# A change to a kernel

A Trainium2 kernel in Tile. Each change is traced through the code before it is run; then its result is given, and at the end why.

## The reference

~~~python
import numpy as np
def setup_inputs():
    batch, n_heads, seq_t, seq_s, channels = 8, 12, 512, 512, 64
    return {
        "x": np.random.randn(batch, n_heads, seq_t, channels).astype(np.float32),
        "y": np.random.randn(batch, n_heads, seq_s, channels).astype(np.float32),
    }
def reference(x: np.ndarray, y: np.ndarray) -> np.ndarray:
    return np.einsum('bhtc,bhsc->bhts', x, y).astype(np.float32)
import numpy as _np_drawn
_drawn = setup_inputs
def setup_inputs():
    _np_drawn.random.seed(105514959)
    return _drawn()
~~~

## The kernel

This version passes the check below.

~~~python
from contextlib import ExitStack
import concourse.bass as bass
import concourse.tile as tile
from concourse import bass_utils, mybir
from concourse._compat import with_exitstack
@with_exitstack
def kernel_body(
    ctx: ExitStack,
    tc: tile.TileContext,
    x: bass.AP,
    y: bass.AP,
    out: bass.AP,
):
    nc = tc.nc
    B, H, T, C = x.shape
    _, _, S, _ = y.shape
    P = 128
    G = 16
    Q = P // G
    R = T // Q
    NG = B * H // G
    NH = 2 * NG
    V = G // 4
    K = 8
    E = R // K
    D = 32
    SLOTS = 5
    TURNS = NH // 2
    SPLIT = V * NH - 2 * V + 1
    GROUP = 4
    MANY = 2
    BANKS = MANY * K + 2
    BEHIND = {SPLIT: range(3), SPLIT + 4: range(3, 5)}
    APART = ((32, 4, 0), (33, 4, 8), (52, 11, 16), (53, 11, 38))
    REST = 60
    TURN = 4 * V
    LANES = TURN // 2
    fp32 = mybir.dt.float32
    bf16 = mybir.dt.bfloat16
    u32 = mybir.dt.uint32
    COPY = mybir.ActivationFunctionType.Copy
    assert C == 2 * D and S == T and R == 2 * D and Q * V == D
    xv = x.rearrange("b h t c -> (b h t c)").rearrange("(g p n) -> g p n", p=P, n=R * C)
    yv = y.rearrange("b h t c -> (b h t c)").rearrange("(g p n) -> g p n", p=P, n=R * C)
    ov = out.rearrange("b h t s -> (b h t s)").rearrange(
        "(o u h q n) -> o h q u n", u=2, h=V, q=Q * E, n=K * S
    )
    wide = out.rearrange("b h t s -> (b h t s)").rearrange(
        "(o u g q n) -> o g q u n", u=2, g=V // 2, q=Q * E, n=2 * K * S
    )
    WIDE = [o for o in range(2 * V, V * NH) if o % (2 * V) >= 2 * V - 2]
    sb = ctx.enter_context(tc.tile_pool(name="sb", bufs=1))
    ps = ctx.enter_context(tc.tile_pool(name="ps", bufs=1, space=bass.MemoryType.PSUM))
    slot_row = sb.tile([P, SLOTS * K * S], fp32, name="slots")
    slots = [slot_row[:, i * K * S:(i + 1) * K * S] for i in range(SLOTS)]
    keep = sb.tile([P, (NG - 1) * R * D + (2 * NG - 1) * R // 2 * D], u32, name="keep")
    xks = [
        keep[:, i * R * D:(i + 1) * R * D].bitcast(bf16).rearrange("p (r c) -> p r c", c=C)
        for i in range(NG - 1)
    ]
    y_places = [
        keep[:, (2 * (NG - 1) + i) * R // 2 * D:(2 * (NG - 1) + i + 1) * R // 2 * D]
        for i in range(2 * NG - 1)
    ]
    ybs = [y_places[:NG - 1], y_places[NG - 1:]]
    x_wide = ybs[1][0].rearrange("p (k h w q) -> p k h w q", k=K, h=2, w=2)
    spare = sb.tile([P, 2, D], fp32, name="spare")
    xbs = [sb.tile([P, K * E * D], u32, name=f"xb{half}") for half in range(2)]
    xTs = [sb.tile([P, K * D * E], u32, name=f"xT{i}") for i in range(2)]
    yTs = [sb.tile([P, D * R // 2], u32, name=f"yT{i}") for i in range(2)]
    pms = [ps.tile([P, 4, S], fp32, name=f"pm{i}") for i in range(2)]
    engines = {"act": nc.scalar, "dve": nc.vector, "pool": nc.gpsimd, "pe": nc.tensor, "sp": nc.sync}
    sems, ticks, known, snaps, writer, readers = {}, {}, {e: {} for e in engines}, {}, {}, {}
    def need(name, points, known_by=None, held=None):
        best = {}
        for p, v in points:
            if known[name].get(p, 0) < v:
                best[p] = max(best.get(p, 0), v)
        for p, v in list(best.items()):
            if any(snaps[q, w].get(p, 0) >= v for q, w in best.items() if q != p):
                del best[p]
        if known_by is not None:
            assert all(p in dict(known_by) and v <= dict(known_by)[p] for p, v in best.items())
        for p, v in best.items():
            if held is not None:
                held.append((p, v))
            elif known_by is None:
                engines[name].wait_ge(sems[p], v)
            known[name][p] = v
            for q, w in snaps[p, v].items():
                known[name][q] = max(known[name].get(q, 0), w)
    lanes = {"act": ("act", *(f"ev{i}" for i in range(LANES))), "dve": ("dve", "tr")}
    def emit(name, make, reads=(), writes=(), dma=None, lane=None, known_by=None, held=None):
        points = [writer[r] for r in (*reads, *writes) if r in writer]
        points += [v for w in writes for v in readers.get(w, ())]
        if name == "pool" and name in ticks:
            points.append((name, ticks[name]))
        need(name, points, known_by, held)
        p, step = (lane or name, 1) if dma is None else (f"dma{dma}", 16)
        if p not in sems:
            sems[p] = tc.alloc_semaphore(p)
        if held is not None:
            held.append(make)
        elif make is not None:
            make().then_inc(sems[p], step)
        at = (p, ticks.get(p, 0) + step)
        ticks[p] = at[1]
        snaps[at] = {**known[name], p: at[1]}
        if dma is None:
            for q in lanes.get(name, (name,)):
                snaps[at][q] = ticks.get(q, 0)
        for r in reads:
            readers.setdefault(r, []).append(at)
        for w in writes:
            writer[w], readers[w] = at, []
    made_slots, loaded, held = [], {}, {}
    in_front = ["dve", "pool", "dve", "act"]
    def copy(name, dst, src, reads, writes):
        emit(
            name,
            lambda: nc.scalar.activation(dst, src, COPY)
            if name == "act"
            else engines[name].tensor_copy(dst, src),
            reads,
            writes,
        )
    def both(i):
        return [("slot", i, 0), ("slot", i, 1)]
    def slot():
        made_slots.append((len(made_slots) + 1) % SLOTS)
        return made_slots[-1]
    def load(n):
        i = loaded[n] = slot()
        emit(
            "sp",
            lambda: nc.sync.dma_start(slots[i], (yv if n % 2 else xv)[n // 2]),
            writes=both(i),
            dma=i,
        )
    def compress(n):
        i = loaded.pop(n)
        g = n // 2
        if n % 2 == 0:
            xk = g % (NG - 1)
            dst = xks[xk].rearrange("p r c -> p (r c)")
            copy("act", dst, slots[i], both(i), [("xk", xk)])
            return
        ys = slots[i].rearrange("p (r c) -> p r c", c=C)
        for half in range(2):
            b = g % (NG - 1 + half)
            yv2 = ybs[half][b].bitcast(bf16).rearrange("p (j c w) -> p j w c", j=R // 2, w=2)
            for ch in range(2):
                copy(
                    in_front[2 * half + ch],
                    yv2[ch * 64:(ch + 1) * 64],
                    ys[half * 64:(half + 1) * 64, :, ch * D:(ch + 1) * D].rearrange(
                        "p (j w) c -> p j w c", w=2
                    ),
                    both(i),
                    [("yb", half, b, ch)],
                )
    def mix(i, name, part):
        g, half = divmod(i, 2)
        ch, u = divmod(part, 2)
        lo = half * 64 + u * D
        xk = g % (NG - 1)
        xv2 = xbs[half].bitcast(bf16).rearrange("p (k e c u) -> p k e c u", k=K, e=E, u=2)
        copy(
            name,
            xv2[part * D:(part + 1) * D, :, :, :, u],
            xks[xk][lo:lo + D, :, ch * D:(ch + 1) * D].rearrange("p (e k) c -> p k e c", k=K),
            [("xk", xk)],
            [("xb", half, part)],
        )
    def transposes(i):
        g, half = divmod(i, 2)
        b = g % (NG - 1 + half)
        emit(
            "dve",
            lambda: nc.vector.transpose(
                xTs[half].rearrange("p (k r e) -> p k e r", k=K, e=E),
                xbs[half].rearrange("p (k e c) -> p k e c", k=K, e=E),
            ),
            [("xb", half, part) for part in range(4)],
            [("xT", half)],
        )
        emit(
            "dve",
            lambda: nc.vector.transpose(
                yTs[half].rearrange("p (r j) -> p j r", r=D),
                ybs[half][b].rearrange("p (j c) -> p j c", c=D),
            ),
            [("yb", half, b, ch) for ch in range(2)],
            [("yT", half)],
            lane=None if half and i > 1 else "tr",
        )
        if half and i > 1:
            emit(
                "dve",
                lambda: nc.vector.tensor_copy(
                    x_wide,
                    xTs[1].rearrange("p (k h q w) -> p k h w q", k=K, h=V, w=2)[:, :, V - 2:],
                ),
                [("xT", 1)],
                [("x_wide",)] + [("yb", 1, 0, ch) for ch in range(2)],
                lane="tr",
            )
    def products(o, k):
        i, half, pm = o // V, o // V % 2, k // 4
        emit("pe", None, [("xT", half), ("yT", half)] + [("x_wide",)] * (half and i > 1), [("pm", pm)],
             known_by=[(f"ev{(2 * o + pm - 2) % LANES}", i + 1), ("tr", i + 1)])
    def four(j, pm, wide):
        half, h = divmod(j, V)
        xT = xTs[half].bitcast(bf16).rearrange("p (k h m) -> p k h m", k=K, h=V)
        yT = yTs[half].bitcast(bf16)
        xw = ybs[1][0].bitcast(bf16).rearrange("p (k h w m) -> p k h w m", k=K, h=2, w=2)
        for b in range(4):
            if not wide:
                last = nc.tensor.matmul(
                    pms[pm][:, b, :], xT[:, 4 * pm + b, h, :], yT[:, h * S:(h + 1) * S],
                    start=True, stop=True,
                )
                continue
            for i in range(2):
                at = V - 2 + i
                last = nc.tensor.matmul(
                    pms[pm][i * 64:(i + 1) * 64, b, :], xw[:, 4 * pm + b, i, j % 2, :],
                    yT[:, at * S:(at + 1) * S],
                    start=True, stop=True,
                )
        return last
    def all_products():
        with nc.tensor.Fori(2, 2 * TURNS + 1, 2) as t:
            counts = nc.tensor.snap(t - 1), t
            def tile(j, wide=False):
                count = counts[j // V]
                if j % V == 0:
                    nc.tensor.wait_ge(sems["tr"], count)
                for pm in range(2):
                    nc.tensor.wait_ge(sems[f"ev{(2 * j + pm - 2) % LANES}"], count)
                    four(j, pm, wide).then_inc(sems["pe"], 1)
            for j in range(2 * V - 2):
                tile(j)
                for o in BEHIND:
                    if o % (2 * V) == j:
                        with nc.tensor.If(t == 2 * (o // (2 * V) + 1)):
                            for step in held[o]:
                                if callable(step):
                                    step().then_inc(sems["pe"], 1)
                                else:
                                    nc.tensor.wait_ge(sems[step[0]], step[1])
            for wide, turns in enumerate((t < 4, t > 2)):
                with nc.tensor.If(turns):
                    for j in range(2 * V - 2, 2 * V):
                        tile(j, bool(wide))
    kept = keep[:, :BANKS * S].bitcast(fp32)
    runs = kept[:, :MANY * K * S].rearrange("p (j n) -> p j n", j=MANY)
    picked = keep[:, 3 * NG * R // 2 * D:].bitcast(bf16)[:, :BANKS * 96].rearrange("p (b m) -> p b m", b=BANKS)
    def pick():
        half, h = divmod(SPLIT % (2 * V), V)
        xT = xTs[half].bitcast(bf16).rearrange("p (k h q u) -> p k h q u", k=K, h=V, u=2)[:, :, h, :, 0]
        under = [("yb", 1, b, ch) for b in range(NG - 3, NG - 1) for ch in range(2)]
        for at, (p, many, first) in enumerate(APART):
            emit(
                "dve",
                lambda: nc.vector.tensor_copy(
                    picked[:, :MANY * K, p:p + 4 * many - 3:4].rearrange("p (j k) e -> p j k e", j=MANY),
                    xT[:, :, first:first + MANY * many].rearrange("p k (j e) -> p j k e", j=MANY),
                ),
                [("xT", half)],
                [("picked", at)] + (under if at == 0 else []),
            )
        emit(
            "dve",
            lambda: nc.vector.tensor_copy(
                picked[:, MANY * K:, 32::4].rearrange("p b (r c) -> p b r c", c=4),
                xT[:, :, REST:].rearrange("p (c b) r -> p b r c", b=2),
            ),
            [("xT", half)],
            [("picked", len(APART))],
        )
    def pieces(o):
        half, h = divmod(SPLIT % (2 * V), V)
        yT = yTs[half].bitcast(bf16)
        held[o] = []
        for g in BEHIND[o]:
            pm = (g - BEHIND[o][0]) % 2
            banks = range(g * GROUP, min(BANKS, (g + 1) * GROUP))
            def make(banks=banks, pm=pm):
                for b, bank in enumerate(banks):
                    last = nc.tensor.matmul(
                        pms[pm][:96, b, :], picked[:, bank, :], yT[:, h * S:(h + 1) * S],
                        start=True, stop=True,
                    )
                return last
            emit(
                "pe", make, [("picked", at) for at in range(len(APART) + 1)] + [("yT", half)],
                [("pm", pm)], held=held[o],
            )
            copy(
                "act" if pm else "dve", kept[:96, banks[0] * S:(banks[-1] + 1) * S],
                pms[pm].rearrange("p j s -> p (j s)")[:96, :len(banks) * S],
                [("pm", pm)], [("xk", g)],
            )
        need("pe", [v for pm in range(2) for v in readers[("pm", pm)]], held=held[o])
    def step(at):
        to = spare[0:17:4, :, at * D // 2:(at + 1) * D // 2]
        emit(
            "pool",
            lambda: nc.gpsimd.dma_start(to, xv[0, 0:5].rearrange("p (a b c) -> p a b c", a=2, c=D)[:, :, 0, :D // 2]),
            dma="side",
        )
    def send():
        dst = ov[SPLIT // V, SPLIT % V][:, 0]
        for p, many, first in APART:
            name = "sp" if many == 4 else "pool"
            if first == APART[-1][2]:
                step(1)
            emit(
                name,
                lambda: engines[name].dma_start(
                    dst[first:first + MANY * many].rearrange("(j e) n -> e j n", j=MANY),
                    runs[p:p + 4 * many - 3:4],
                ),
                reads=[("xk", g) for g in range(NG - 1)],
                dma=made_slots[-1] if name == "sp" else "side",
            )
        emit(
            "sp",
            lambda: nc.sync.dma_start(
                dst[REST:].rearrange("r (c n) -> (r c) n", c=4), kept[32:93:4, MANY * K * S:]
            ),
            reads=[("xk", g) for g in range(NG - 1)],
            dma=made_slots[-1],
        )
    def store(o, s):
        i, h = divmod(o, V)
        to, src = ov[i, h], slots[s]
        if o in WIDE:
            second = o % 2
            to = wide[i, V // 2 - 1]
            if 0 < s + 1 - second < SLOTS:
                if second:
                    src = slot_row[:, (s - 1) * K * S:(s + 1) * K * S]
                    emit("sp", lambda: nc.sync.dma_start(to, src), reads=both(s - 1) + both(s), dma=s)
                return
            to = to[:, :, second * K * S:(second + 1) * K * S]
        if o == SPLIT:
            to, src = to[:, 1], src[1::2]
        emit("sp", lambda: nc.sync.dma_start(to, src), reads=both(s), dma=s)
    def result(o, s):
        for k in range(0, K, 4):
            pm = k // 4
            products(o, k)
            emit(
                "act",
                lambda: nc.scalar.activation(
                    slots[s][:, k * S:(k + 4) * S], pms[pm].rearrange("p j s -> p (j s)"), COPY
                ),
                [("pm", pm)],
                [("slot", s, pm)],
                lane=f"ev{(2 * o + pm) % LANES}",
            )
        if o < V * NH - 1:
            store(o, s)
    def prepare(i):
        if i < NH:
            transposes(i)
        if i + 1 < NH:
            for part in range(4):
                mix(i + 1, "dve", part)
    with tc.tile_critical(sync_engine=mybir.EngineType.Pool) as work:
        for at in (LANES - 2, LANES - 1):
            sems[f"ev{at}"] = tc.alloc_semaphore(f"ev{at}")
            ticks[f"ev{at}"] = 1
            nc.scalar.sem_inc(sems[f"ev{at}"], 1)
        for g in range(SLOTS):
            load(g)
        step(0)
        for half, name in enumerate(("dve", "pool")):
            emit(
                name,
                lambda: engines[name].memset(xbs[half], 0.0),
                writes=[("xb", half, part) for part in range(4)],
            )
        front = []
        for n in range(2 * NG):
            if n == 11:
                result(3, slot())
            compress(n)
            mix(n // 4, "pool", n % 4)
            if n == 4:
                transposes(0)
            if n < 5:
                load(n + SLOTS)
            elif n in (6, 8):
                load(n // 2 + 7)
            elif n < 10:
                front.append(slot())
            if n > 7 and n < 11:
                result(n - 8, front[n - 8])
            if n == 9:
                transposes(1)
        prepare(2)
        for o in range(V, V * NH):
            result(o, slot())
            if o in BEHIND:
                pieces(o)
            if o == max(BEHIND):
                send()
            if o % V == V - 1:
                prepare(o // V + 2)
            if o == SPLIT - V - 1:
                pick()
        all_products()
    with tc.tile_critical() as rest:
        need("dve", [(p, ticks[p]) for p in ("dmaside", *(f"dma{i}" for i in range(SLOTS)))])
    tc.add_manual_dep(
        rest, work.name,
        mybir.DependencyInfo(mybir.DependencyClass.NoSync, mybir.DependencyReason.DATA),
        reason="the transfers are awaited behind the work",
    )
    last = nc.sync.dma_start(wide[NH - 1, V // 2 - 1][:, :, K * S:], slots[made_slots[-1]])
    tc.add_manual_dep(
        last.ins, rest.name,
        mybir.DependencyInfo(mybir.DependencyClass.NoSync, mybir.DependencyReason.DATA),
        reason="the other transfers are awaited while the last store runs",
    )
_INS = ['x', 'y']
_OUTS = [((8, 12, 512, 512), 'float32')]
def kernel(**inputs):
    import numpy as _np
    import concourse.bacc as _bacc
    import concourse.tile as _tile
    from concourse import mybir as _mybir
    from concourse.bass_utils import run_bass_kernel_spmd as _run
    nc = _bacc.Bacc("TRN2", target_bir_lowering=False, num_devices=1)
    arrays, args = {}, []
    for name in _INS:
        a = _np.ascontiguousarray(inputs[name])
        if a.dtype.kind in "iu":
            a = a.astype(_np.int64)
        arrays[f"in_{name}_dram"] = a
        args.append(nc.dram_tensor(f"in_{name}_dram", a.shape, _mybir.dt.from_np(a.dtype), kind="ExternalInput").ap())
    for i, (shape, dtype) in enumerate(_OUTS):
        dt = _mybir.dt.from_np(_np.dtype(dtype))
        args.append(nc.dram_tensor(f"out_{i}_dram", shape, dt, kind="ExternalOutput").ap())
    with _tile.TileContext(nc) as tc:
        kernel_body(tc, *args)
    r = _run(nc, [arrays], core_ids=[0])
    got = tuple(r.results[0][f"out_{i}_dram"] for i in range(len(_OUTS)))
    return got[0]
~~~

## The check

Each version is built for the chip and then run in the instruction-level simulator with its race detector on. The run must end, and the outputs must be finite and agree with the reference within bounds. A version can fail by a data race, a semaphore race, a deadlock, NaN or inf, wrong values, a read of memory that it has not written, or a refusal by the build. The simulator fills memory that was never written with NaN and refuses most reads of bytes that still belong to an earlier tile. Tile gives a tile its slot at its first write; tiles of one tag take their slots in the order in which the code first writes them, while other ready work may be reordered; a deadlock over slots is found when the kernel is built.

## Change 1, to the kernel above

~~~diff
--- before.py
+++ after.py
@@ -48,7 +48,7 @@
     wide = out.rearrange("b h t s -> (b h t s)").rearrange(
         "(o u g q n) -> o g q u n", u=2, g=V // 2, q=Q * E, n=2 * K * S
     )
-    WIDE = [o for o in range(2 * V, V * NH) if o % (2 * V) >= 2 * V - 2]
+    WIDE = [o for o in range(2 * V, V * NH - 2 * V) if o % (2 * V) >= 2 * V - 2]
     sb = ctx.enter_context(tc.tile_pool(name="sb", bufs=1))
     ps = ctx.enter_context(tc.tile_pool(name="ps", bufs=1, space=bass.MemoryType.PSUM))
     slot_row = sb.tile([P, SLOTS * K * S], fp32, name="slots")
@@ -192,9 +192,9 @@
             ),
             [("yb", half, b, ch) for ch in range(2)],
             [("yT", half)],
-            lane=None if half and i > 1 else "tr",
-        )
-        if half and i > 1:
+            lane=None if (i + 1) * V - 1 in WIDE else "tr",
+        )
+        if (i + 1) * V - 1 in WIDE:
             emit(
                 "dve",
                 lambda: nc.vector.tensor_copy(
@@ -207,7 +207,7 @@
             )
     def products(o, k):
         i, half, pm = o // V, o // V % 2, k // 4
-        emit("pe", None, [("xT", half), ("yT", half)] + [("x_wide",)] * (half and i > 1), [("pm", pm)],
+        emit("pe", None, [("xT", half), ("yT", half)] + [("x_wide",)] * ((i + 1) * V - 1 in WIDE), [("pm", pm)],
              known_by=[(f"ev{(2 * o + pm - 2) % LANES}", i + 1), ("tr", i + 1)])
     def four(j, pm, wide):
         half, h = divmod(j, V)
@@ -249,7 +249,7 @@
                                     step().then_inc(sems["pe"], 1)
                                 else:
                                     nc.tensor.wait_ge(sems[step[0]], step[1])
-            for wide, turns in enumerate((t < 4, t > 2)):
+            for wide, turns in enumerate((t % (2 * TURNS - 2) == 2, t % (2 * TURNS - 2) != 2)):
                 with nc.tensor.If(turns):
                     for j in range(2 * V - 2, 2 * V):
                         tile(j, bool(wide))
@@ -337,14 +337,10 @@
         i, h = divmod(o, V)
         to, src = ov[i, h], slots[s]
         if o in WIDE:
-            second = o % 2
-            to = wide[i, V // 2 - 1]
-            if 0 < s + 1 - second < SLOTS:
-                if second:
-                    src = slot_row[:, (s - 1) * K * S:(s + 1) * K * S]
-                    emit("sp", lambda: nc.sync.dma_start(to, src), reads=both(s - 1) + both(s), dma=s)
-                return
-            to = to[:, :, second * K * S:(second + 1) * K * S]
+            if o % 2:
+                to, src = wide[i, V // 2 - 1], slot_row[:, (s - 1) * K * S:(s + 1) * K * S]
+                emit("sp", lambda: nc.sync.dma_start(to, src), reads=both(s - 1) + both(s), dma=s)
+            return
         if o == SPLIT:
             to, src = to[:, 1], src[1::2]
         emit("sp", lambda: nc.sync.dma_start(to, src), reads=both(s), dma=s)
@@ -420,7 +416,7 @@
         mybir.DependencyInfo(mybir.DependencyClass.NoSync, mybir.DependencyReason.DATA),
         reason="the transfers are awaited behind the work",
     )
-    last = nc.sync.dma_start(wide[NH - 1, V // 2 - 1][:, :, K * S:], slots[made_slots[-1]])
+    last = nc.sync.dma_start(ov[NH - 1, V - 1], slots[made_slots[-1]])
     tc.add_manual_dep(
         last.ins, rest.name,
         mybir.DependencyInfo(mybir.DependencyClass.NoSync, mybir.DependencyReason.DATA),
~~~

### Trace

**Step 1. The hunks in order.**
- `WIDE`: `range(2 * V, V * NH)` becomes `range(2 * V, V * NH - 2 * V)`. It governs transposes, products and stores.
- `transposes`: the lane of the yT transpose, and whether x_wide is copied, now hang on `(i + 1) * V - 1 in WIDE`. Touches semaphores `tr` and `dve`, and bytes `ybs[1][0]`.
- `products`: the `("x_wide",)` read follows the same test.
- `all_products`: the turn conditions become `t % (2 * TURNS - 2) == 2` and `!= 2`.
- `store`: the fallback for pairs that wrap round the slots goes; odd members store both slots, even ones store nothing.
- The final store: `ov[NH - 1, V - 1]` in place of the half of `wide[NH - 1, ...]`.

**Step 2. Numbers.** G=16, Q=8, R=64, NG=6, NH=12, V=4, K=8, E=8, TURNS=6, SPLIT=41, LANES=8. BEHIND keys are 41 and 45. Old WIDE: 14, 15, 22, 23, 30, 31, 38, 39, 46, 47. The new range is 8..39, so 46 and 47 leave and nothing else does.

**Step 3. Does the new membership test equal the old one except for i=11?** For i=3, 5, 7, 9 the value (i+1)·4−1 is 15, 23, 31, 39, all in WIDE. For i=11 it is 47, now out. For i=1 it is 7, below the range. Even i give 3, 11, 19, 27, 35, 43, each 3 modulo 8, so out. Only i=11 changes.

**Step 4. Count of `tr`.** The wait is `nc.tensor.wait_ge(sems["tr"], count)` with count i+1. Each i must therefore add exactly one. For i=0, 1 and even i, the yT transpose goes on `tr`. For i=3, 5, 7, 9 the yT transpose goes on `dve` and the x_wide copy on `tr`. For i=11 the lane expression gives `"tr"` and no copy follows. The total is 12, and at t=12, j=4, `counts[1]` is 12. A missing lane move would have hung PE here; both edits came together.

**Step 5. Does the `known_by` assert hold at products(44)?** Its points are xT 1 as (dve, n), yT 1 as (tr, 12), the last writer of pm (a pe point, which the snapshot of pm's reader carries), and the readers of pm. The snapshot made at (tr, 12) takes `lanes["dve"]`, so it carries the dve tick of the xT transpose emitted just before. The dve point is dropped, and (tr, 12) is within `("tr", i + 1)`. The pm reader is on lane ev(2o+pm−2)%8: for o=44, pm=0 that is lane 86%8=6, used by result 43. It fits.

For products(46), pieces(45) ran between. `need("pe", [... readers[("pm", pm)]], held=held[o])` gave PE both pm readers, so nothing of pm remains to wait for, and the xT and yT points are already known. The assert passes without the x_wide read.

**Step 6. PE conditions by hand.** Fori gives t = 2, 4, 6, 8, 10, 12, and the modulus is 10. t=2 gives 2; 4, 6, 8 give themselves; 10 gives 0; 12 gives 2. So narrow tiles run at t=2 and t=12, wide ones at 4..10. Exactly one `If` is taken each trip. Turn t=12 is o=40..47, which matches WIDE, and t=4..10 is o=8..39. Each `tile` still increments `pe` once per pm, so the pe count is unchanged.

**Step 7. Can `t % 10` and `!=` be built?** The passing code uses `t - 1`, `t == ...`, `t < 4` and `t > 2`. Remainder and inequality are new operators on the loop value. The printed code does not define them, and the Trainium skill does not say. No printed line shows a refusal; this stays a residual doubt.

**Step 8. What do the last narrow tiles read?** `four(6, pm, False)` has half=1, h=2: it reads `xT[:, 4*pm+b, 2, :]`, 128 columns, from xTs[1], and `yT[:, 1024:1536]`. transposes(11), called by prepare(11) at o=39, wrote both. It waits on the PE readers of i=9 and on the DVE copy that read xT 1 at i=9, since both are in `readers[("xT", 1)]`. PE waits on tr ≥ 12, and the yT transpose on the same engine comes after the xT one. Is the order of the two DVE completions assumed? The Trainium skill calls VectorE's queue strict FIFO, and the kernel's snapshot rule records exactly this for the lane pair. Turn 0 used the same operands for i=1, so shapes and banks are legal: [128, 512] fp32 is one bank.

**Step 9. x_wide bytes without the i=11 copy.** They lie in `ybs[1][0]`, `y_places[5]`. The last wide reader is o=39 in turn 4. Nobody reads them at t=12. Picked starts at u32 18432, that is `y_places[8]`, and kept covers 9216 of the first 10240, so neither touches y_places[5].

**Step 10. Store slots.** After twelve loads and the front slots, result o≥3 uses slot (o+3)%5. Pairs: 14/15 use 2, 3; 22/23 use 0, 1; 30/31 use 3, 4; 38/39 use 1, 2. All adjoin, so `slot_row[:, (s - 1) * K * S:(s + 1) * K * S]` never starts below 0 and names the right pair. The removed wrap branch served only 46/47 (slots 4, 0). Even members return with no store, and `reads=both(s - 1) + both(s)` guards the later overwrite of both.

**Step 11. Results 46 and 47.** 46 is no longer in WIDE: it stores `slots[4]` to `ov[11, 2]` on dma4, one increment of 16 as before. Its partitions are p = 2q+u, matching narrow tiles. 47 is excluded by `if o < V * NH - 1`, and its slot is 50%5=0, `made_slots[-1]`. The last DMA writes `ov[11, 3]`, destination shape [64, 2, 4096], the same as before. In DRAM h=3 is disjoint from h=2, so no overlap with the still-running stores. Its read of slots follows `work`, since Tile sees the tile access there. With narrow data in both slots, the output rows agree.

**Step 12. Side effects on held waits.** The dve tick count falls by one after i=11, and pieces(45) records its values from `ticks` after that, so waits and increments stay consistent. pieces(41) was recorded after pick at o=36, earlier than or apart from this change. send uses dma3 at o=45, unaffected.

**Step 13. Weighing.** The turn set, the `tr` count, the lanes, the slots and the store layout all agree that the last turn is narrow. The riskiest new access is the narrow read of xTs[1] and yTs[1] at t=12, closed by `lane=None if (i + 1) * V - 1 in WIDE else "tr"`, which brings tr to 12. The remaining doubt is the building of `%` and `!=`. The forecast is a pass.

Verdict before the run: it passes the check (chance of passing: 88 in 100).

### Result

The version passed the check. It also gave the right result on a Trainium2 chip.

## Why change 1 passed

A near version deadlocked:

~~~text
DeadlockException: Deadlock detected!
simulate(): machine quiescent with 43 timeline(s) still parked — deadlock:
  core 0 I-548: parked on SemWait { wait: SyncWait { sync_type: semaphore, id: 112, ant_name: Some("pe"), wait_mode: sem_ge_imm, wait_value: Some(77), wait_reg: None }, receive_overhead_ns: 4 }
  core 0 I-558: parked on SemWait { wait: SyncWait { sync_type: semaphore, id: 101, ant_name: Some("ev7"), wait_mode: sem_ge_imm, wait_value: Some(11), wait_reg: None }, receive_overhead_ns: 0 }
  core 0 I-561: parked on SemWait { wait: SyncWait { sync_type: semaphore, id: 112, ant_name: Some("pe"), wait_mode: sem_ge_imm, wait_value: Some(80), wait_reg: None }, receive_overhead_ns: 7 }
[cut]
~~~

From that version to this one (the hunks that bear on the fault; 5 others are left out):

~~~diff
--- before.py
+++ after.py
@@ -250,5 +250,5 @@
                                 else:
                                     nc.tensor.wait_ge(sems[step[0]], step[1])
-            for wide, turns in enumerate((t % 10 == 2, t % 10 > 2)):
+            for wide, turns in enumerate((t % (2 * TURNS - 2) == 2, t % (2 * TURNS - 2) != 2)):
                 with nc.tensor.If(turns):
                     for j in range(2 * V - 2, 2 * V):
~~~

The change makes the sixth turn narrow as well as the first, so every trip of `Fori(2, 2 * TURNS + 1, 2)` must enter exactly one branch. The easiest slip is at t=10. With TURNS=6 the modulus is 10, and t=10 leaves 0. The second condition, `t % (2 * TURNS - 2) != 2`, is true for 0, so o=38 and o=39 run as wide tiles.

The near version wrote `t % 10 > 2`. There t=10 satisfies neither test, so those two tiles and their four `pe` increments, 77 to 80, are skipped.

The message fits. I-548 waits for `pe` 77, the first half of o=38 (2·38+1): likely the ACT copy. I-561 waits for `pe` 80, the last half of o=39: likely the DVE transpose overwriting xTs[1]. I-558 waits for ev7 at 11, the second copy of o=39: likely the store of that pair. PE itself would next need ev6 at 11, which result 39 gives after `pe` 79; that wait is likely in the cut part. So a ring closes.

The rule comes from the code: `emit` counts two `pe` ticks per tile, so each tile must run in exactly one branch. The `tr` lane on i=11 likewise keeps its count at 12.

The trace in hindsight. The forecast was right; step 6 decided it, taking t=10 to remainder 0 and into `!=`.

Step 12 is false in "earlier than or apart from this change": prepare(11) runs at o=39, as step 8 says, so pieces(41) is recorded after transposes(11) and the dve values of its own copies also fall by one. They stay consistent, since they come from `ticks`. Its "send uses dma3 at o=45, unaffected" is also off: the dve values that `send` waits for fall by one likewise, and its Pool transfers count on dmaside, not dma3.

Step 10's "served only 46/47" is loose: `result` never calls `store` for 47, so the wrap branch served 46 alone.

Step 5's "The dve point is dropped" is false: at products(44) both the xT and yT points are already known to PE, through the DVE copies awaited in pieces(41), whose snapshots hold tr 12. The assert still holds.

The result settles step 7's doubt about `%` and `!=`. Step 11's "Tile sees the tile access there" rests on the builder.

To carry over. When a loop's turns are split between two conditional branches, evaluate both conditions for every trip, remainder 0 included, and check that exactly one branch runs, since counted semaphores assume each tile's increments.
